# A change to a kernel

A Trainium2 kernel in raw Bass. Each change is traced through the code before it is run; then its result is given, and at the end why.

## The inputs

From the reference program:

~~~python
D_MODEL = 1024
BATCH = 1
SEQ = 512
DEPTH = 1
HEAD_DIM = 64
N_HEADS_A = 8
N_HEADS_B = 8
N_HEADS = N_HEADS_A + N_HEADS_B
D_A = N_HEADS_A * HEAD_DIM
D_B = N_HEADS_B * HEAD_DIM
D_MIX = D_A + D_B
N_IDX_HEADS = 4
IDX_DIM = 64
TOPK_MAX = 256
DIL_PATTERNS = ((128, 1), (512, 4), (2048, 16))
BLOCK = 128
N_BUCKETS = 32
MAX_DISTANCE = 128
EPS = 1e-6
SPLITS = (D_A, D_A, D_A, D_A, N_IDX_HEADS * IDX_DIM, IDX_DIM, N_IDX_HEADS, D_B, D_B, D_B, D_B)
D_IN = sum(SPLITS)
N_HEADS_2 = 8
N_KV = 2
GROUP = N_HEADS_2 // N_KV
ROT_DIM = HEAD_DIM // 4
ROPE_THETA = 500000.0
CMP_BLOCK = 32
CMP_STRIDE = 16
CMP_HIDDEN = 4 * HEAD_DIM
SEL_BLOCK = 64
SEL_TOPK = 16
WINDOW = 512
Q_BLOCK = 128
N_NSA_BRANCHES = 3
ATTN_WIDTH = N_HEADS_2 * HEAD_DIM
KV_WIDTH = N_KV * HEAD_DIM
POOL_WIDTH = 512
POOL_WINDOWS = (2, 4, 8, 16)
POOL_GROUP = POOL_WIDTH // len(POOL_WINDOWS)
D_FF = 4 * D_MODEL
IN_WIDTH = sum(IN_SIZES)
NEG_INF = -1e30
FORCE_SCORE = 1e4
_drawn_inputs = setup_inputs
def setup_inputs(seed=0):
    out = dict(first_inputs(seed))
    for name, value in second_inputs(seed + 1).items():
        if name != "x":
            out[name + "_2"] = value
    return out
def setup_inputs(seed=0):
    import zlib
    import numpy as np
    out = dict(_drawn_inputs(seed))
    spreads = {}
    factors = {'norm_gain': 5.57,
     'rel_bias': 6.114,
     'q_norm_a': 8.0,
     'k_norm_a': 8.0,
     'q_norm_b': 8.0,
     'k_norm_b': 8.0,
     'cmp_pe_k_2': 64.0,
     'cmp_pe_v_2': 64.0,
     'norm_mix_2': 8.0,
     'cmp_k_w1_2': 8.0,
     'cmp_k_w2_2': 8.0,
     'cmp_v_w1_2': 8.0,
     'cmp_v_w2_2': 8.0,
     'w_branch_attn_2': 8.0,
     'pool_scale_2': 25.301,
     'norm_mlp_2': 37.083}
    for name, (base, spread) in spreads.items():
        noise = np.random.default_rng([zlib.crc32(name.encode()), seed]).standard_normal(out[name].shape)
        drawn = base * np.exp(spread * noise) if base else spread * noise
        out[name] = __import__('jax').numpy.asarray(drawn.astype(out[name].dtype))
    for name, factor in factors.items():
        out[name] = (out[name] * factor).astype(out[name].dtype)
    return out
~~~

## The kernel

This version passes the check below. Parts that the changes do not touch are left out, as marked.

~~~python
from contextlib import ExitStack
import numpy as np
import concourse.bass as bass
from concourse import mybir
F32 = mybir.dt.float32
F32R = mybir.dt.float32r
ALU = mybir.AluOpType
ACT = mybir.ActivationFunctionType
AX = mybir.AxisListType
P = 128
S = 512
D = 1024
# ... lines 13 to 15 left out
NH = 8
# ... lines 17 to 36 left out
NCP = NC + 1
# ... lines 38 to 46 left out
UNIT = 1024
FIRST = IDX_HEADS * HD + HD + IDX_HEADS
RAW_UNITS, HI_UNITS = 5, 4
# ... lines 50 to 52 left out
NP = NF // 2
# ... lines 54 to 78 left out
    half = N_BUCKETS // 2
# ... lines 80 to 88 left out
    def cols(a, c, n, at=0, width=512):
# ... lines 90 to 116 left out
def build(nc, w, out):
# ... lines 118 to 125 left out
    steps1 = [(i, br, 2 * c + r) for br in ("b", "a") for c in range(4) for i in range(NT) for r in range(2)]
    steps2 = [(i, br, 2 * m + r) for i in range(NT) for m in range(NH // 2) for br in ("s", "w") for r in range(2)]
    combos = [t for t, (i, br, h) in enumerate(steps1) if br == "a" and i > 0]
    NS = len(steps1)
# ... lines 130 to 141 left out
    LOW1 = {1: F0 + 1, **{step // 2 * 2 + 2: u for step, u in HIGH1.items()}}
# ... lines 143 to 149 left out
    ROW_AT = {60: ((0, 0), (0, 1)), 62: ((0, 2),), 64: ((0, 3), (0, 4)), 66: ((0, 5),), 68: ((1, 0),)}
    PAIRS, GROUPS, VALUES = NS // 8, NS // 4, NS // 2
    ROUNDS = TOPK // 8 * (NT - 1)
    GB_HIGH = {9 * n + 7: unit_of[("gb", 6 + n)] for n in range(2)}
    BRANCH_HIGH = {59: 0, 62: 1}
    A1 = [("qi", 0), ("qi", 1), ("ki", 0)]
    LAST_ORDER = {g: (2, 3, 1, 0) if g == "va" else range(NT) for g in HEADED}
    A1 += [(g, i) for g in HEADED for i in LAST_ORDER[g]]
    A1_DENSE = len(A1)
    A1 += FILL1
    A2 = [(g, i) for g in ("kv2", "kwvg", "q2") for i in range(NT)]
    A2 += [("pool", g) for g in range(4)]
    A2 += [("rawk", 0), ("rawv", 0), ("hidk", 0), ("hidv", 0)]
    A2 += [("ga", e) for e in range(4)]
    A2 += [("kcmp", 0), ("vcmp", 0)]
    A2 += [tile for g in range(4) for tile in (("ga", 4 + g), ("pm", g))]
    A2 += [("gb", e) for e in range(2)]
    A2_DENSE = len(A2)
    A2 += FILL2
    A3 = [("ff", c) for c in range(DFF // P)]
    AT = {tile: n for n, tile in enumerate(A1 + A2 + A3)}
    BRANCH = [(0, 1), (1, 1), (0, 0), (1, 0)] + [(e, n) for e in range(2, KC) for n in (1, 0)]
# ... lines 172 to 178 stand in the diff
    T2 += [("kcT", 0)] + [("ec", n) for n in range(2)]
# ... lines 180 to 185 stand in the diff
        def sem(name):
            return ctx.enter_context(nc.semaphore(name))
        bank = [ctx.enter_context(nc.psum_tensor(f"bank{b}", [P, 512], F32)) for b in range(8)]
        x = sb("x", [P, NT, D])
        x_at = nc.sbuf_base - 4 * NT * D
        hT_at = nc.sbuf_base
        hT = sb("hT", [P, KC * 512])
        wring_at = nc.sbuf_base
        wring = sb("wring", [P, (RAW_UNITS + HI_UNITS) * UNIT + KC * S])
        consts = sb("consts", [P, C_END])
        junk_at = nc.sbuf_base
        junk = sb("junk", [P, D])
        small = sb("small", [P, V_END])
        stats = sb("stats", [P, 424])
        ARENA = 28932
        arena_at = nc.sbuf_base
        arena = sb("arena", [P, ARENA])
        used = [0]
        def region(n, at=None):
            if at is not None:
                return arena[:, at:at + n]
            used[0] += n
# ... lines 208 to 217 left out
        score_of = {i: xflat[:, r] for i, r in spans.items()}
# ... lines 219 to 234 left out
        logits1 = [xflat[:, at:at + P * (n // 2 + 1)] for n, at in enumerate(logits_at)]
# ... lines 236 to 284 left out
        places = {"x": x_at, "hT": hT_at, "wring": wring_at, "arena": arena_at, "junk": junk_at}
        def half(name, n, at):
            return nc.alloc_sbuf_tensor_at(name, [P, n], F32R, offset=places[at[0]] + 4 * at[1])
        h_tmp = {"h2": [qk1[:, 1, 3, m, :] for m in (0, 3)], "h3": ptmp}
        h_hi = half("h_hi", KC * S, ("hT", 0))
        h_lo = half("h_lo", KC * S, ("wring", (RAW_UNITS + HI_UNITS) * UNIT))
# ... lines 291 to 311 left out
        blk_part = lambda m, part: blk_pair[m].rearrange("p (j h n) -> p h j n", j=16, h=2)[:, part, :, :]
# ... lines 313 to 325 left out
        u_lo = [half(f"u_lo{n}", UNIT, ("wring", UNIT * n)) for n in range(RAW_UNITS)]
        u_hi = [half(f"u_hi{n}", UNIT, ("wring", UNIT * (RAW_UNITS + n))) for n in range(HI_UNITS)]
        branch_at = [2 * SLOT + UNIT * n for n in range(5)]
        br_lo = [half(f"br_lo{n}", UNIT, ("wring", branch_at[n])) for n in range(3)]
        br_hi = [half(f"br_hi{n}", UNIT, ("wring", branch_at[3 + n])) for n in range(2)]
# ... lines 331 to 333 left out
        qi_hi = half("qi_hi", 2 * S, ("arena", early_at + 8 * S))[:, :].rearrange("p (c s) -> p c s", c=2)
        qi_lo = half("qi_lo", 2 * S, ("arena", early_at))[:, :].rearrange("p (c s) -> p c s", c=2)
        ki_hi = half("ki_hi", S, ("arena", early_at + 10 * S))
        ki_lo = half("ki_lo", S, ("arena", early_at + 2 * S))
        qk1_half = half("qk1_half", 2 * 4 * 4 * S, ("arena", 0))[:, :].rearrange("p (b c m s) -> p b c m s", b=2, c=4, m=4)
        vb_half = half("vb_half", 4 * S, ("arena", v1_at))[:, :].rearrange("p (k n) -> p k n", n=S)
        zb_half = half("zb_half", 4 * S, ("arena", zT_at + 4 * S))[:, :].rearrange("p (k n) -> p k n", n=S)
        late_at = (0, UNIT * (RAW_UNITS + 2))
        late_raw = [wring[:, at:at + UNIT].rearrange("p (k n) -> p k n", n=S) for at in late_at]
        late_half = [half(f"late_half{n}", UNIT, ("wring", at))[:, :].rearrange("p (k n) -> p k n", n=S) for n, at in enumerate(late_at)]
        za_half = half("za_half", 2 * S, ("arena", zT_at))[:, :].rearrange("p (k n) -> p k n", n=S)
        sp_half = half("sp_half", 4 * S, ("arena", strips_at + 4 * S))[:, :].rearrange("p (k n) -> p k n", n=S)
        v1_at_of = {"vb": (v1_at, zT_at), "va": (v1_at + NT * 512, strips_at)}
        by_part = lambda a: a.rearrange("p (i h m d) -> p i h m d", i=2, h=NH, m=2)
        v1_both = {g: [by_part(half(f"{g}_both{n}", 4 * S, ("arena", at))[:, :]) for n, at in enumerate(places_of)]
                   for g, places_of in v1_at_of.items()}
        v1_raw = {g: [by_part(arena[:, at:at + 4 * S]) for at in places_of] for g, places_of in v1_at_of.items()}
        PT_AT = 2 * UNIT
        pt1_size = (3 * P, 7 * P)
        pt1_at = {}
        for n in (1, 0):
            for part in ("hi", "lo"):
                for r in range(2):
# ... lines 357 to 362 stand in the diff
        Q_HI, Q_LO, K_HI, K_LO = range(4)
        OUTS, MIX_HI, MIX_LO = Q_HI, Q_LO, K_HI
        mix_place = lambda k: (0, k - 4) if k >= 4 else (1, k)
        def wo_raw(n, k, count=1):
            if n == 0:
                return v1["vb"][:, k:k + count, :] if k < 4 else qk1[:, 0, k - 4:k - 4 + count, K_LO, :]
            return late_raw[k // 2][:, k % 2:k % 2 + count, :] if k < 4 else qk1[:, 0, k - 4:k - 4 + count, OUTS, :]
        def wo_low_of(n, k, count=1):
            if n == 0:
                return vb_half[:, k:k + count, :] if k < 4 else qk1_half[:, 0, k - 4:k - 4 + count, K_LO, :]
            return late_half[k // 2][:, k % 2:k % 2 + count, :] if k < 4 else qk1_half[:, 0, k - 4:k - 4 + count, OUTS, :]
        def wo_high_of(n, k, count=1):
            if n == 1 and k < 4:
                return sp_half[:, k:k + count, :]
            if n == 1:
                return za_half[:, k - 4:k - 3, :] if k < 6 else qk1_half[:, 1, 2:3, (K_LO, OUTS)[k % 2], :]
            return zb_half[:, k:k + count, :] if k < 4 else qk1_half[:, 1, (k - 4) // 2:(k - 4) // 2 + 1, (K_LO, OUTS)[k % 2], :]
        w2o_hi = [half(f"w2o_hi{n}", SLOT, ("arena", SLOT * n)) for n in range(2)]
        w2o_lo = [half(f"w2o_lo{n}", SLOT, ("wring", SLOT * n)) for n in range(2)]
        m_hi = [half(f"m_hi{k}", S, ("arena", 2 * SLOT + S * k if k < 6 else 26752 + S * (k - 6))) for k in range(KC)]
        m_lo = [half(f"m_lo{k}", S, ("arena", ga_at + S * k)) for k in range(KC)]
        unit_at = [16384, 18560, 18560 + 2 * D]
# ... lines 385 to 389 left out
        s_lo = [half(f"s_lo{n}", PAIR, ("wring", PAIR * n)) for n in range(PAIR_PLACES)]
        f_at = (("arena", 26752), ("hT", 0), ("hT", 2 * D), ("arena", 24704), ("arena", 27776))
        f_low_at = (("wring", 12288), ("hT", D), ("hT", 3 * D), ("arena", 24704 + D), ("junk", 0))
        f_hi = [half(f"f_hi{n}", D, at) for n, at in enumerate(f_at)]
        f_lo = [half(f"f_lo{n}", D, at) for n, at in enumerate(f_low_at)]
        f_sum = [wring[:, 12288:12288 + D], hT[:, D:2 * D], hT[:, 3 * D:4 * D], arena[:, 24704 + D:24704 + 2 * D], junk[:, 0:D]]
        f_place = lambda m: 4 if m == 1 else m % 4
        pair_place = lambda m: (m + 2) % PAIR_PLACES
        pair_raw = lambda m: wring[:, PAIR * pair_place(m):PAIR * (pair_place(m) + 1)]
        sum_raw = [(wring[:, SLOT + PAIR * n:SLOT + PAIR * n + D], wring[:, SLOT + PAIR * n + D:SLOT + PAIR * (n + 1)]) for n in range(2)]
        sum_raw += [(junk[:, 0:D], arena[:, 27776:27776 + D])]
        f1_at = (2 * SLOT, 2 * SLOT + PAIR, 0, PAIR)
        def f1_half(h):
            return wring[:, f1_at[h % 4]:f1_at[h % 4] + PAIR].rearrange("p (k n) -> p k n", k=KC)
        def f1_cols(h):
            return w["w_ff1_2"][:, 2 * P * h:2 * P * (h + 1)].rearrange("(k p) n -> p k n", p=P)
        sum_out = [wring[:, 12288:12288 + D], arena[:, 26752:26752 + D]]
        ff_pair = lambda j: ffT[:, 2 * j:2 * j + 2, :].rearrange("p c s -> p (c s)")
        def score_of1(u):
            i = steps1[u][0]
# ... lines 410 to 415 left out
        ident = consts[:, C_ID:C_ID + P]
# ... lines 417 to 473 left out
        t_full = sem("t_full")
        t_free = sem("t_free")
# ... lines 476 to 492 left out
        pv_done = sem("pv_done")
# ... lines 494 to 539 left out
        pt_hi_done = sem("pt_hi_done")
# ... lines 541 to 566 left out
        def slot(name, width=512):
            s = number[name] % RING
            return wring[:, s * SLOT:(s + 1) * SLOT].rearrange("p (k n) -> p k n", n=width)
# ... lines 570 to 586 left out
        def raw_free(u):
# ... lines 588 to 591 left out
            return unit_free(U2 - 1) if u == U2 + 3 else (r_full, R_BRANCH) if u == U2 + 4 else (pv_done, VALUES)
        def hi_free(u):
# ... lines 594 to 597 left out
            return unit_free(U2 - 1) if u == U2 + 2 else (r_full, R_BRANCH) if u == U2 + 3 else (pv_done, VALUES)
        def raw_unit(u):
            return wring[:, UNIT * raw_place(u):UNIT * raw_place(u) + unit_cols(u)]
# ... lines 601 to 605 left out
        def _(sp):
# ... lines 607 to 613 left out
            def load_branch(e):
# ... lines 615 to 617 left out
                for at, cols, width, view in branch[e]:
                    dst = wring[:, branch_at[e % 3] + at:branch_at[e % 3] + at + cols]
# ... lines 620 to 654 left out
            sp.wait_ge(pv_done, VALUES // 2)
# ... lines 656 to 666 left out
            for n, (name, parts) in enumerate(groups):
# ... lines 668 to 674 left out
                if name == "wo1":
                    sp.wait_ge(a_free, A1_END)
                    sp.wait_ge(t_full, TT[("pt", NS - 1)] + 1)
# ... lines 678 to 703 left out
                if name == "w2o1":
                    sp.wait_ge(pv_done, VALUES + NS)
# ... lines 706 to 713 left out
            def load_pair(j):
                if j < 2:
                    sp.wait_ge(*last_use("w2o1"))
                elif j == 2:
# ... lines 718 to 769 left out
        def _(pe):
# ... lines 771 to 776 left out
            def t_bank(tile):
                n = TT[tile]
                if n >= 2:
                    pe.wait_ge(t_free, n - 1)
                return bank[4 + n % 2]
# ... lines 782 to 791 left out
            def nat_unit(name, k, width=512, tiles=range(NT), behind=None):
                u = unit_of[(name, k)]
                pe.wait_ge(u_lo_done, u + 1)
                for i in tiles:
                    if k == 0:
# ... lines 797 to 799 left out
                        elif name == "kv2":
# ... lines 801 to 810 left out
                    elif i == tiles[-1] and NT - 1 in tiles:
# ... lines 812 to 824 left out
            def h_transposes(name, xn, base, tiles=range(NT)):
                for i in tiles:
                    pe.wait_ge(xn_done, base - NT + i + 1)
                    for c in range(2):
                        b = t_bank((name, i, c))
                        for k in range(4):
                            last = nc.tensor.transpose(b[:, k * P:(k + 1) * P],
                                                       xn[:, i % 2, (4 * c + k) * P:(4 * c + k + 1) * P], ident)
                        last.then_inc(t_full, 1)
            def turn_heads(g, i):
                pe.wait_ge(headed_done, NT * ("kb", "qb", "ka", "qa").index(g) + i + 1)
                b = t_bank(("qk", g, i))
                for c in range(4):
                    last = nc.tensor.transpose(b[:, c * P:(c + 1) * P], raws[i][:, c * P:(c + 1) * P], ident)
                last.then_inc(t_full, 1)
# ... lines 840 to 871 left out
            b = t_bank(("rsb", 0))
            for i in range(NT):
                last = mm(b[:, i * P:(i + 1) * P], ones, diag[i], start=True, stop=True)
            last.then_inc(t_full, 1)
# ... lines 876 to 890 left out
            def index_weights():
                pe.wait_ge(a_free, AT[("ki", 0)] + 1)
                b = t_bank(("wi", 0))
                for i in range(NT):
                    last = nc.tensor.transpose(b[:, i * IDX_HEADS:(i + 1) * IDX_HEADS], wiT[:, i * P:(i + 1) * P],
                                               ident[HD:HD + IDX_HEADS, HD:HD + IDX_HEADS])
                last.then_inc(t_full, 1)
            INDEX_AT = {1: (0, 2), 2: (0, 2), 3: (0, 1)}
            def behind_kb(k, i):
                if (k, i) == (0, 2):
                    index_weights()
                if k > 0 and i in INDEX_AT[k]:
                    index_products(k, INDEX_AT[k].index(i))
            for k in range(4):
                nat_unit("kb", k, tiles=(3, 0, 1, 2) if k == 0 else range(NT), behind=behind_kb)
            for g, done in zip(HEADED[1:], ("kb", "qb", None, "ka", "qa")):
                for k in range(4):
                    nat_unit(g, k, tiles=LAST_ORDER[g] if k == 3 else range(NT))
                    if done is not None and k in (1, 2):
                        turn_heads(done, 2 * k - 2)
                        turn_heads(done, 2 * k - 1)
            pe.wait_ge(a_free, AT[("va", 3)] + 1)
            def pair1(t, done):
                for n, (q, k) in enumerate(((Q_HI, K_HI), (Q_HI, K_LO), (Q_LO, K_HI))):
                    for u in (t, t + 1):
                        i, br, h = steps1[u]
                        m = "ba".index(br)
                        last = mm(score_of1(u), qk1_half[rows(h), m, h // 2, q, i * P:(i + 1) * P],
                                  qk1_half[rows(h), m, h // 2, k, 0:(i + 1) * P], start=(n == 0), stop=(n == 2))
                if done:
                    last.then_inc(s_full, done)
# ... lines 922 to 931 stand in the diff
                if n == 0 and r == 0:
                    pe.wait_ge(v2_lo_done, NT * (1 + o // 4))
                if r == 0 and q >= 2:
                    pe.wait_ge(o_free, q - 1)
                both = [(j, part) for j in range(end) for part in ("hi", "lo")]
                order = both[:-1] + [(end, "hi"), (end, "lo")] + both[-1:]
                for j, part in order:
                    first, cols = (0, P) if j == end else (P * (2 * (end - j) - 1), 2 * P)
                    at = 2 * P * (r + 1) - cols
                    last = mm(bank[6 + q % 2][:, at:at + cols], v1_both[g][j // 2][:, j % 2, h, :, :].rearrange("p m d -> p (m d)"),
                              pt1[n, part, r][:, first:first + cols], start=((j, part) == order[0]), stop=((j, part) == order[-1]))
                last.then_inc(pv_done, 1)
            def product1(b, i, n, j):
                k = MIXED[j]
                at, c = mix_place(k)
                return three(b, (wo_high_of(n, k)[:, 0, :], wo_low_of(n, k)[:, 0, :]), slice(0, 512),
                             (qk1_half[:, at, c, MIX_HI, :], qk1_half[:, at, c, MIX_LO, :]), slice(i * P, (i + 1) * P),
                             False, j == 0, j == KC - 1)
            def row1(n, j):
                k = MIXED[j]
                if j == 0:
                    pe.wait_ge(a_free, A1_END)
# ... lines 954 to 966 left out
            pe.wait_ge(t_free, TT[("qk", "qb", 3)] + 1)
            pe.wait_ge(rel_free, IDX_HEADS * (NT - 1))
            for t in range(0, NS + 6, 2):
                if t == HALF:
                    pe.wait_ge(t_free, TT[("qk", "qa", 3)] + 1)
                if t < NS:
# ... lines 973 to 977 left out
                    elif t % NH != 2:
# ... lines 979 to 1027 left out
            for n in range(4):
                if n == 2:
                    pe.wait_ge(rope_done, 1)
                for g in range(G2):
                    b = t_bank(("kv", n, g)) if n < 3 else bank[6 + g]
                    for i in range(NT):
                        last = nc.tensor.transpose(b[:, i * P:(i + 1) * P],
                                                   dup[:, n, i, g, :, :].rearrange("p r d -> p (r d)"), ident)
                    last.then_inc(t_full if n < 3 else side_full, 1)
                t_unit("pool", n)
            pe.wait_ge(t_free, TT[("kv", 1, G2 - 1)] + 1)
# ... lines 1039 to 1056 left out
            for c in range(4):
                if c >= 2:
                    pe.wait_ge(side_free, c - 1)
                b = t_bank(("q2", c)) if c < 2 else bank[4 + c]
                for i in range(NT):
                    last = nc.tensor.transpose(b[:, i * P:(i + 1) * P], q2[:, i * 512 + c * P:i * 512 + (c + 1) * P], ident)
                last.then_inc(t_full if c < 2 else side_full, 1)
# ... lines 1064 to 1079 left out
            for e in range(4, 8):
                if e == 7:
                    pe.wait_ge(kcn_done, 1)
                    b = t_bank(("kcT", 0))
                    for g in range(G2):
                        last = nc.tensor.transpose(b[:, g * NCP:g * NCP + NC], kcn[0:NC, g, :, :].rearrange("p r d -> p (r d)"),
                                                   ident[0:NC, 0:NC])
                    last.then_inc(t_full, 1)
# ... lines 1088 to 1092 left out
            pe.wait_ge(t_free, TT[("q2", 1)] + 1)
# ... lines 1094 to 1105 left out
            for n in range(2):
                pe.wait_ge(cp_done, n + 1)
                b = t_bank(("ec", n))
                for k in range(4):
                    last = nc.tensor.transpose(b[:, k * P:(k + 1) * P], ec[:, (4 * n + k) * P:(4 * n + k + 1) * P], ident)
                last.then_inc(t_full, 1)
            t_unit("gb", 2, range(GB2_FRONT))
            pe.wait_ge(a_free, AT[("vcmp", 0)] + 1)
            pe.wait_ge(t_free, TT[("ec", 1)] + 1)
# ... lines 1115 to 1133 left out
            def turn2(u):
                pe.wait_ge(scaled, NS + u + 1)
                b = t_bank(("pt", NS + u))
                for j in range(steps2[u][0] + 1):
                    last = nc.tensor.transpose(b[:, j * P:(j + 1) * P], logits2[u % 6][:, j * P:(j + 1) * P], ident)
                last.then_inc(t_full, 1)
            def value2(t):
                i, br, h = steps2[t]
                o, at, n = t // NH, t % NH // 4 * 256, t // 2 % 2
                pe.wait_ge(t_free, TT[("pt", NS + t + 1)] + 1)
# ... lines 1144 to 1148 left out
                for j in range(i + 1):
                    for part in (pt_hi, pt_lo):
                        last = mm(bank[6 + o % 2][:, at:at + 256], v2_both[:, "sw".index(br), j, h // GROUP, :, :].rearrange("p m d -> p (m d)"),
                                  part[n][:, 256 * j:256 * (j + 1)], start=(br == "s" and j == 0 and part is pt_hi),
                                  stop=(br == "w" and j == i and part is pt_lo))
                last.then_inc(pv_done, 2)
# ... lines 1155 to 1166 left out
            for t in range(0, NS + 6, 2):
                if t < NS:
# ... lines 1169 to 1173 left out
                    elif t % 4 == 0:
# ... lines 1175 to 1286 left out
        def _(act):
# ... lines 1288 to 1292 left out
            def take(tile):
# ... lines 1294 to 1300 left out
                elif kind == "ki":
# ... lines 1302 to 1304 left out
                elif kind in ("va", "vb"):
# ... lines 1306 to 1308 left out
                elif kind in ("kb", "qb", "ka", "qa"):
                    m = NT * ("kb", "qb", "ka", "qa").index(kind) + i
                    if m >= NT:
                        act.wait_ge(t_full, TT[("qk", "kb", 0)] + m - NT + 1)
# ... lines 1313 to 1316 left out
                elif kind == "kv2":
# ... lines 1318 to 1321 left out
                elif kind == "kwvg":
# ... lines 1323 to 1325 left out
                elif kind == "q2":
                    last = run(q2[:, i * 512:(i + 1) * 512], b[:, :], ACT.Copy)
                elif kind == "pool":
                    last = run(uT[:, i, :], b[:, :], ACT.Copy)
                elif kind in ("rawk", "rawv"):
# ... lines 1331 to 1333 left out
                elif kind == "hidk":
                    for c in range(2):
                        last = run(hidk[:, c, :, 0:NC], b[:, 64 * c:64 * c + G2 * NC].rearrange("p (g c) -> p g c", g=G2), ACT.Gelu_apprx_tanh)
                elif kind == "hidv":
# ... lines 1338 to 1341 left out
                elif kind == "kcmp":
                    src = b[0:NC, 0:G2 * HD].rearrange("p (g d) -> p g d", g=G2).unsqueeze(2).to_broadcast([NC, G2, 2, HD])
                    last = run(kcn[0:NC, :, :, :], src, ACT.Copy)
                elif kind == "vcmp":
# ... lines 1346 to 1348 left out
                elif kind == "gb" and i >= 2:
                    last = run(gbT[:, i, :], b[:, :], ACT.Copy)
                elif kind in ("ga", "gb"):
                    last = run((gaT if kind == "ga" else gbT)[:, i, :], b[:, :], ACT.Sigmoid)
                elif kind == "pm":
# ... lines 1354 to 1356 left out
                elif kind == "ff":
# ... lines 1358 to 1367 left out
            def head_root(g):
# ... lines 1369 to 1372 left out
                key = g[0] == "k"
                run(head_norm, squares_sum, ACT.Sqrt, scale=1.0 / HD if key else 1.0 / HD / SCALE ** 2,
                    bias=small[:, V_EPS:V_EPS + 1] if key else small[:, V_EPSQ:V_EPSQ + 1]).then_inc(head_root_done, 1)
            def head_high(g, i):
                n = TT[("qk", g, i)]
                act.wait_ge(t_full, n + 1)
# ... lines 1379 to 1393 left out
            def branch_high(e):
                act.wait_ge(branch_in[e % 3], 32 * (e // 3 + 1))
                if e == 2:
                    act.wait_ge(t_full, TT[("pt", NS + 59)] + 1)
                if e >= 3:
                    act.wait_ge(r_full, R_BRANCH + branch_last[e - 3] + 1)
                run(br_hi[e % 3][:, :], wring[:, branch_at[e % 3]:branch_at[e % 3] + UNIT], ACT.Copy).then_inc(br_hi_done, 1)
            def input_high(name, i):
                for c in range(2):
                    act.wait_ge(t_free, TT[(name, i, c)] + 1)
# ... lines 1404 to 1429 left out
            def block_high(m):
                act.wait_ge(t_free, TT[("kv", m, G2 - 1)] + 1)
                if m == 0:
                    act.wait_ge(t_full, TT[("kv", 1, G2 - 1)] + 1)
# ... lines 1434 to 1436 left out
            def dense(tile):
# ... lines 1438 to 1449 left out
                if tile == ("gb", 1):
                    for n in range(2):
                        k = TT[("ec", n)]
                        act.wait_ge(t_full, k + 1)
# ... lines 1454 to 1491 left out
                    head_root(g)
            def mixed_high(o, cols=slice(0, S)):
                act.wait_ge(gated_done, o + 1 + (o == PAIRS - 1 and cols.start > 0))
                at, c = mix_place(MIXED[o])
                run(qk1_half[:, at, c, MIX_HI, cols], zT[:, MIXED[o], cols], ACT.Copy).then_inc(mixed_hi_done, 1)
            def wo_high(m):
                n, k, count = WO[m]
                act.wait_ge(wo_in[2 * n + k // 4], 32 if n == 1 and k < 4 else 16)
                if m == 0:
                    act.wait_ge(mixed_lo_done, 4)
                if (n, k) == (0, 5):
                    act.wait_ge(gated_done, 5)
                if (n, k) == (0, 7):
                    act.wait_ge(gated_done, 6)
                if n == 1 and k in (4, 5):
                    act.wait_ge(mixed_lo_done, k + 1)
                if (n, k) == (1, 7):
                    act.wait_ge(gated_done, 7)
                if n == 1 and k < 4:
                    act.wait_ge(l_done, HALF + NH * (3 if k < 2 else 4))
                run(wo_high_of(n, k, count), wo_raw(n, k, count), ACT.Copy).then_inc(wo_hi_done, 1)
            def silu(tile):
# ... lines 1514 to 1519 stand in the diff
                k = TT[("pt", u)]
                act.wait_ge(t_full, k + 1)
                if o >= 1:
                    act.wait_ge(pv_done, 4 * (o - 1) + 2 * (i // 2) + r + 1)
                run(turned_place("hi", i, r), bank[4 + k % 2][:, 0:(i + 1) * P].rearrange("p (m s) -> p m s", s=P), ACT.Copy)\
                    .then_inc(pt_hi_done, 1)
            def low_rows_of(q):
                act.wait_ge(pv_done, 2 * q + 2)
                if q >= 1:
# ... lines 1529 to 1535 stand in the diff
                    exps(t, steps1, 0, den, logits1)
                    exps(t + 1, steps1, 0, den, logits1)
                if 10 <= t < NS and t % NH == 2:
                    low_rows_of(2 * ((t - 10) // NH))
                if t >= 14 and t % NH == 6:
                    low_rows_of(2 * ((t - 14) // NH) + 1)
                for u in (t, t + 1):
                    if u in SILU_AT:
                        for n in range(2):
                            silu(FILL1[2 * SILU_AT[u] + n])
                    if u in HIGH1:
                        high(HIGH1[u])
                    if u in WO_HIGH:
                        wo_high(WO_HIGH[u])
                if t - 2 in MIX_AT:
                    mixed_high(MIX_AT[t - 2])
                if t == NS:
                    low_rows_of(GROUPS - 2)
            mixed_high(7, slice(0, S // 2))
            for m in (8, 9):
                wo_high(m)
            low_rows_of(GROUPS - 1)
# ... lines 1558 to 1570 left out
            def split_high(m):
                if m == 2:
                    act.wait_ge(kc_lo_done, 10)
                if m < 4:
                    n = TT[("kv", 2, m)] if m < 2 else 0
                    act.wait_ge(*((t_full, n + 1) if m < 2 else (side_full, m - 1)))
                    run(kT2_hi[:, m, :], bank[4 + n % 2 if m < 2 else 4 + m][:, :], ACT.Copy).then_inc(qk2_hi_done, 1)
                else:
                    c = m - 4
                    n = TT[("q2", c)] if c < 2 else 0
                    act.wait_ge(*((t_full, n + 1) if c < 2 else (side_full, c + 1)))
                    run(q2T_hi[:, c, :], bank[4 + n % 2 if c < 2 else 4 + c][:, :], ACT.Copy, scale=SCALE).then_inc(qk2_hi_done, 1)
            for tile in A2[:A2_DENSE]:
# ... lines 1584 to 1600 left out
                if tile == ("ga", 7):
                    act.wait_ge(t_free, TT[("kcT", 0)] + 1)
# ... lines 1603 to 1631 left out
            def prob_high(u):
                n, r = u // 2 % 2, u % 2
                k = TT[("pt", NS + u)]
                blocks = steps2[u][0] + 1
                act.wait_ge(t_full, k + 1)
                if u >= 4:
                    act.wait_ge(pv_done, VALUES + 2 * (u // 2) - 2)
                run(pt_hi[n][:, :].rearrange("p (j r s) -> p j r s", r=2, s=P)[:, 0:blocks, r, :],
                    bank[4 + k % 2][:, 0:blocks * P].rearrange("p (j s) -> p j s", s=P), ACT.Copy).then_inc(pt_hi_done, 1)
            def low_rows(o):
                act.wait_ge(pv_done, VALUES + NH * (o + 1))
# ... lines 1643 to 1676 left out
            for e in range(KC):
# ... lines 1678 to 1680 left out
                run(w2o_hi[n][:, c], wring[:, SLOT * n:SLOT * (n + 1)][:, c], ACT.Copy).then_inc(w2o_hi_done, 1)
# ... lines 1682 to 1687 left out
            def unit_hi(m):
                if m % 2 == 0:
                    act.wait_ge(half_in[m // 2 % 4], 16 * (m // 8 + 1))
                if m == 2:
                    act.wait_ge(t_full, TT[("h3", NT - 1, 1)] + 1)
# ... lines 1693 to 1707 left out
            def place_free(m, side):
                if m >= 4:
                    act.wait_ge(pair_used, m - 3)
                elif side == "w":
                    act.wait_ge(a_full, AT[("ff", min(NF - 3 + m, NF - 1))] + 1)
                elif m > 0:
# ... lines 1714 to 1722 left out
            def side_high(m):
                if m != 1:
                    place_free(m, "f")
                f, hi, total = ff_pair(m % NP), f_hi[f_place(m)], f_sum[f_place(m)]
                if m < NP:
                    act.wait_ge(side_diff_done, m + 1)
                    run(hi[:, 0:512], f[:, 256:768], ACT.Copy)
                    run(hi[:, 512:D], total[:, 512:D], ACT.Copy).then_inc(f_hi_done, 1)
                else:
                    act.wait_ge(side_sum_done, NP + 2 * (m - NP) + 2)
                    run(hi[:, 0:512].rearrange("p (q s) -> p q s", q=2), f.rearrange("p (q s) -> p q s", q=4)[:, 0:4:3, :], ACT.Copy)
                    run(hi[:, 512:768], total[:, 512:768], ACT.Copy).then_inc(f_hi_done, 1)
# ... lines 1735 to 1783 left out
        def _(dve):
# ... lines 1785 to 1790 left out
            def norm(base, i, xn):
                dve.wait_ge(sq_done, base + i + 1)
                step(v.reciprocal(rs[:, base + i:base + i + 1], rs[:, base + i:base + i + 1]))
                if i >= 2:
                    dve.wait_ge(t_full, TT[("h2" if base == NT else "h3", i - 2, 1)] + 1)
# ... lines 1796 to 1807 left out
            def head_low(g, i):
                n = TT[("qk", g, i)]
# ... lines 1810 to 1812 left out
                hi, lo = (Q_HI, Q_LO) if g[0] == "q" else (K_HI, K_LO)
                v.scalar_tensor_tensor(place[:, :, lo, :], bank[4 + n % 2][:, :].rearrange("p (c s) -> p c s", c=4),
                                       small[:, gain:gain + 1], place[:, :, hi, :].bitcast(F32), ALU.mult, ALU.subtract).then_inc(t_free, 1)
# ... lines 1816 to 1820 left out
            def branch_low(e):
                dve.wait_ge(br_hi_done, e + 1)
                v.tensor_tensor(br_lo[e % 3][:, :], wring[:, branch_at[e % 3]:branch_at[e % 3] + UNIT],
                                br_hi[e % 3][:, :].bitcast(F32), ALU.subtract).then_inc(br_lo_done, 1)
            def take_halves(name, i, factor, lo):
                tmps = [h_tmp[name][c].rearrange("p (k s) -> p k s", k=4) for c in range(2)]
                for c in range(2):
                    n = TT[(name, i, c)]
                    if i > 0:
                        dve.wait_ge(h_lo_done, halves(name, i, c) - 1)
                    dve.wait_ge(t_full, n + 1)
                    by = zT[:, 4 * c:4 * c + 4, i * P:(i + 1) * P] if factor is None else \
                        small[:, factor + 4 * c:factor + 4 * c + 4].unsqueeze(2).to_broadcast([P, 4, P])
                    v.tensor_tensor(tmps[c], bank[4 + n % 2][:, :].rearrange("p (k s) -> p k s", k=4), by, ALU.mult).then_inc(t_free, 1)
                for c in range(2):
                    m = halves(name, i, c)
                    dve.wait_ge(h_hi_done, m + 1)
                    part = lambda t: t[:, :].rearrange("p (k s) -> p k s", k=KC)[:, 4 * c:4 * c + 4, i * P:(i + 1) * P]
                    v.tensor_tensor(part(lo), tmps[c], part(h_hi).bitcast(F32), ALU.subtract).then_inc(h_lo_done, 1)
# ... lines 1840 to 1862 left out
            for i in range(NT):
                v.tensor_scalar(diag[i], ident, rs[:, i:i + 1], None, ALU.mult).then_inc(diag_done, 1)
# ... lines 1865 to 1870 left out
            row_bank = bank[4 + TT[("rsb", 0)] % 2]
            dve.wait_ge(a_free, AT[("ki", 0)] + 1)
            dve.wait_ge(t_full, TT[("rsb", 0)] + 1)
            v.tensor_tensor(kiT, kiT, row_bank[:, :], ALU.mult).then_inc(ki_scaled, 1)
            v.tensor_copy(rs_row[0], row_bank[:, 0:3 * P])
            v.tensor_copy(rs_row[1], row_bank[:, 3 * P:S]).then_inc(t_free, 1)
# ... lines 1877 to 1879 left out
            dve.wait_ge(t_full, TT[("wi", 0)] + 1)
            by_tile = rs[:, 0:NT].unsqueeze(2).to_broadcast([P, NT, IDX_HEADS])
            v.tensor_tensor(wi, bank[4 + TT[("wi", 0)] % 2][:, 0:NT * IDX_HEADS].rearrange("p (i h) -> p i h", i=NT), by_tile, ALU.mult)\
                .then_inc(t_free, 1)
            dve.wait_ge(t_free, TT[("wi", 0)] + 1)
# ... lines 1885 to 1909 left out
                counts = per_slot[g]
                if done is not None:
                    for i in range(NT):
                        head_sum(done, i)
                low(unit_of[(g, 3)])
                if done is not None:
                    head_invert(done)
                search(counts[0])
                for k in range(3):
                    if g != "va":
                        low(unit_of[(g, k)] + HI_UNITS)
                    if done is not None and k > 0:
                        head_low(done, 2 * k - 2)
                        head_low(done, 2 * k - 1)
                    search(counts[k + 1])
            low(F0)
            def bias1(t):
                i, br, h = steps1[t]
                g = t // NH
                if g >= 2 and i == 0 and h % 2 == 0:
                    dve.wait_ge(strips_in[g % 2], 16 * (P // COPIES) * (g // 2))
                if br == "a" and i > 0:
                    c = combos.index(t)
# ... lines 1933 to 1938 stand in the diff
                dve.wait_ge(pt_hi_done, u + 1)
                v.tensor_tensor(turned_place("lo", i, h % 2), bank[4 + k % 2][:, 0:(i + 1) * P].rearrange("p (m s) -> p m s", s=P),
                                turned_place("hi", i, h % 2).bitcast(F32), ALU.subtract).then_inc(t_free, 1)
            def collect1(q):
                o, n = q // 2, q % 2
                dve.wait_ge(lo_rows_done, q + 1)
                for r in range(2):
                    cut = slice(2 * P * r, 2 * P * (r + 1))
                    last = v.tensor_tensor(qk1[r * HD:(r + 1) * HD, o // 4, o % 4, OUTS, 2 * P * n:2 * P * (n + 1)],
                                           bank[6 + q % 2][0:HD, cut], low_rows1[:, cut], ALU.add)
                last.then_inc(o_free, 1)
            def mix(o, cols=slice(0, S)):
                k = MIXED[o]
                dve.wait_ge(o_free, 2 * o + (1 if cols.stop < S else 2))
                dve.wait_ge(z_done, FILL1.index(("zb" if k >= 4 else "za", k % 4)) + 1)
                v.tensor_tensor(zT[:, k, cols], zT[:, k, cols], qk1[:, o // 4, o % 4, OUTS, cols], ALU.mult).then_inc(gated_done, 1)
            def gate_rows(tile):
                n = AT[tile]
                z = zT[:, (0 if tile[0] == "za" else 4) + tile[1], :]
                if tile == ("za", 0):
                    dve.wait_ge(pv_done, VALUES // 2)
                dve.wait_ge(a_full, n + 1)
                v.tensor_tensor(z[:, 0:3 * P], bank[n % 2][:, 0:3 * P], rs_row[0], ALU.mult)
# ... lines 1962 to 1973 left out
            def score1(u):
                n = (steps1[u][0] + 1) * P
                b = bias1(u)
                dve.wait_ge(s_full, u + 1)
                if u >= 8:
                    dve.wait_ge(t_full, TT[("pt", u - 8)] + 1)
                v.tensor_tensor_reduce(logits1[u % 8], score_of1(u), b, -1.0, BIG, ALU.add, ALU.min, negm[:, u:u + 1]).then_inc(l_done, 1)
            dve.wait_ge(strips_b_in, 16 * P // COPIES)
            for t in range(0, NS + 4, 2):
# ... lines 1983 to 1986 left out
                    v.reciprocal(den[:, t - 2:t], den[:, t - 2:t]).then_inc(rden_done, 1)
                if t < NS:
                    score1(t + 1)
                if t >= 12 and t % NH == 4:
                    collect1(2 * ((t - 12) // NH))
                if t >= 16 and t % NH == 0:
                    collect1(2 * ((t - 16) // NH) + 1)
                if t in MIX_AT:
                    mix(MIX_AT[t])
                if t == NS + 2:
                    collect1(GROUPS - 2)
                    mix(7, slice(0, S // 2))
                for tile in FILL1:
                    if GATE_AT[tile] in (t, t + 1):
                        gate_rows(tile)
                if t == 0:
                    for i in range(1, NT):
                        v.tensor_scalar(mask_of[i], score_of[i], TAKEN, NEG, ALU.not_equal, ALU.mult).then_inc(masks_done, 1)
                if t - 4 in MIX_AT:
                    mixed_low(MIX_AT[t - 4])
                for u in (t, t + 1):
                    if u in LOW1:
# ... lines 2009 to 2015 stand in the diff
            mixed_low(7, slice(0, S // 2))
            dve.wait_ge(wo_lo_done, 9)
            for m in (9, 10):
                wo_low(m)
            collect1(GROUPS - 1)
            mix(7, slice(S // 2, S))
            wo_low(11)
            mixed_low(7, slice(S // 2, S))
            for m in (12, 13):
                wo_low(m)
            for u in range(2):
                low(U2 + u)
            dve.wait_ge(x_in, 16 * NT)
            for i in range(NT):
                add_x(0, i, [0])
                if i >= 1:
                    take_halves("h2", i - 1, V_G2, h_lo)
                add_x(0, i, [1])
                norm(NT, i, xn2)
                if i == 0:
                    low(U2 + 2)
            take_halves("h2", NT - 1, V_G2, h_lo)
# ... lines 2038 to 2068 left out
            v.tensor_tensor(fold, ident[:, 0:G2 * NC], ident[:, G2 * NC:2 * G2 * NC], ALU.add).then_inc(kc_lo_done, 1)
            for c in range(4):
                hidden_low(0, c)
            for m in range(2):
                pe_at = (V_PEK, V_PEV)[m]
                for g in range(G2):
                    n = TT[("kv", m, g)]
                    dve.wait_ge(t_full, n + 1)
# ... lines 2077 to 2083 left out
                    last.then_inc(t_free, 1)
# ... lines 2085 to 2092 left out
            for m in range(4):
# ... lines 2094 to 2097 left out
                src = bank[4 + TT[("kv", 2, m)] % 2] if m < 2 else bank[4 + m]
                v.tensor_tensor(kT2_lo[:, m, :], src[:, :], kT2_hi[:, m, :].bitcast(F32), ALU.subtract)\
                    .then_inc(t_free if m < 2 else side_free, 1)
# ... lines 2101 to 2106 left out
            for c in range(4):
                dve.wait_ge(qk2_hi_done, 4 + c + 1)
                src = bank[4 + TT[("q2", c)] % 2] if c < 2 else bank[4 + c]
                v.scalar_tensor_tensor(q2T_lo[:, c, :], src[:, :], SCALE, q2T_hi[:, c, :].bitcast(F32), ALU.mult, ALU.subtract)\
                    .then_inc(t_free if c < 2 else side_free, 1)
# ... lines 2112 to 2132 left out
            n = TT[("kcT", 0)]
            dve.wait_ge(t_full, n + 1)
# ... lines 2135 to 2137 left out
            last.then_inc(t_free, 1)
# ... lines 2139 to 2160 left out
            for n in range(2):
                part = ec[:, 512 * n:512 * (n + 1)].rearrange("p (m c) -> p m c", c=NCP)
                v.tensor_tensor(part, part, cden[:, 16 * n:16 * (n + 1)].unsqueeze(2).to_broadcast([P, 16, NCP]), ALU.mult).then_inc(cp_done, 1)
            for n in range(2):
                k = TT[("ec", n)]
                dve.wait_ge(t_full, k + 1)
                dve.wait_ge(kc_hi_done, 13 + n)
                cut = slice(512 * n, 512 * n + 512)
                v.tensor_tensor(ecT_lo[:, cut], bank[4 + k % 2][:, :], ecT_hi[:, cut].bitcast(F32), ALU.subtract).then_inc(t_free, 1)
            def bias2(t):
                return strip0[:, (NT - 1 - steps2[t][0]) * P:S]
            def prob_low(u):
                n, r = u // 2 % 2, u % 2
                k = TT[("pt", NS + u)]
                blocks = steps2[u][0] + 1
                part = lambda a: a[n][:, :].rearrange("p (j r s) -> p j r s", r=2, s=P)[:, 0:blocks, r, :]
                dve.wait_ge(pt_hi_done, NS + u + 1)
                v.tensor_tensor(part(pt_lo), bank[4 + k % 2][:, 0:blocks * P].rearrange("p (j s) -> p j s", s=P),
                                part(pt_hi).bitcast(F32), ALU.subtract).then_inc(t_free, 1)
# ... lines 2180 to 2194 left out
            def attn_low(i):
                dve.wait_ge(at_hi_done, i + 1)
                part = lambda a: a[:, :].rearrange("p (k s) -> p k s", k=4)[:, :, i * P:(i + 1) * P]
                v.tensor_tensor(part(a_lo), attnT[:, :, i * P:(i + 1) * P], part(a_hi).bitcast(F32), ALU.subtract).then_inc(at_lo_done, 1)
            def last_low(g):
                dve.wait_ge(last_hi_done, g + 1)
                part = lambda a: a[:, :].rearrange("p (k s) -> p k s", k=4)[:, 2 * g:2 * g + 2, S - P:S]
                v.tensor_tensor(part(a_lo), attnT[:, 2 * g:2 * g + 2, S - P:S], part(a_hi).bitcast(F32), ALU.subtract).then_inc(last_lo_done, 1)
            dve.wait_ge(strip0_in, 16)
            def score2(u):
# ... lines 2205 to 2208 left out
                if u >= 6:
                    dve.wait_ge(t_full, TT[("pt", NS + u - 6)] + 1)
# ... lines 2211 to 2250 left out
            for e in range(KC):
# ... lines 2252 to 2260 left out
                v.tensor_tensor(w2o_lo[n][:, c], wring[:, SLOT * n:SLOT * (n + 1)][:, c], w2o_hi[n][:, c].bitcast(F32), ALU.subtract)\
# ... lines 2262 to 2286 left out
            def lows(m):
                f, hi, lo, total = ff_pair(m % NP), f_hi[f_place(m)], f_lo[f_place(m)], f_sum[f_place(m)]
# ... lines 2289 to 2292 left out
                if m < NP:
                    v.tensor_tensor(lo[:, 0:512], f[:, 256:768], hi[:, 0:512].bitcast(F32), ALU.subtract)
                    v.tensor_tensor(lo[:, 512:D], total[:, 512:D], hi[:, 512:D].bitcast(F32), ALU.subtract).then_inc(f_lo_done, 1)
                else:
                    by_side = lambda a: a.rearrange("p (q s) -> p q s", q=2)
                    v.tensor_tensor(by_side(lo[:, 0:512]), f.rearrange("p (q s) -> p q s", q=4)[:, 0:4:3, :], by_side(hi[:, 0:512]).bitcast(F32), ALU.subtract)
                    v.tensor_tensor(lo[:, 512:768], total[:, 512:768], hi[:, 512:768].bitcast(F32), ALU.subtract).then_inc(f_lo_done, 1)
# ... lines 2300 to 2365 left out
        def _(pool):
# ... lines 2367 to 2392 left out
            def value_low(g, i):
                pool.wait_ge(a_free, AT[(g, i)] + 1)
                hi, raw = v1_both[g][i // 2][:, i % 2, :, 0, :], v1_raw[g][i // 2][:, i % 2, :, 1, :]
                nc.gpsimd.tensor_tensor(v1_both[g][i // 2][:, i % 2, :, 1, :], raw, hi.bitcast(F32), ALU.subtract).then_inc(v2_lo_done, 1)
# ... lines 2397 to 2402 left out
            def combine(t):
                i, _, h = steps1[t]
# ... lines 2405 to 2419 left out
            for u in range(NS):
                if u % 2 == 0:
                    pool.wait_ge(rden_done, u // 2 + 1)
                g.tensor_scalar(logits1[u % 8], logits1[u % 8], den[:, u:u + 1], unit_factor, ALU.mult, ALU.mult).then_inc(scaled, 1)
# ... lines 2424 to 2463 left out
            for u, (i, br, h) in enumerate(steps2):
# ... lines 2465 to 2476 left out
                if u in (59, 61):
                    pool.wait_ge(br_hi_done, 1)
                    part = slice((u - 59) * 256, (u - 59) * 256 + 512)
                    g.tensor_tensor(br_lo[0][:, part], wring[:, branch_at[0]:branch_at[0] + UNIT][:, part], br_hi[0][:, part].bitcast(F32),
# ... lines 2481 to 2501 left out
            def side_sum(m):
                if m >= 4:
                    pool.wait_ge(pair_used, m - 3)
                elif m > 1:
# ... lines 2506 to 2542 left out
def kernel(**inputs):
    from concourse import bacc
    from concourse.bass_utils import run_bass_kernel_spmd
    a = {k: np.asarray(v) for k, v in inputs.items()}
# ... lines 2547 to 2564 left out
    w = {n: nc.dram_tensor(f"in_{n}", v.shape, F32, kind="ExternalInput").ap() for n, v in arrays.items()}
    out = nc.dram_tensor("out", (1, S, D), F32, kind="ExternalOutput").ap()
    build(nc, w, out)
    r = run_bass_kernel_spmd(nc, [{f"in_{n}": v for n, v in arrays.items()}], core_ids=[0])
    return r.results[0]["out"]
~~~

## The check

Each version is built for the chip and then run in the instruction-level simulator with its race detector on. The run must end, and the outputs must be finite and agree with the reference within bounds. A version can fail by a data race, a semaphore race, a deadlock, NaN or inf, wrong values, a read of memory that it has not written, or a refusal by the build. The simulator fills memory that was never written with NaN and refuses most reads of bytes that still belong to an earlier tile.

## Change 1, to the kernel above

~~~diff
--- before.py
+++ after.py
@@ -172,7 +172,7 @@
     branch_last = {e: max(BRANCH.index((e, 0)), BRANCH.index((e, 1))) for e in range(KC)}
     A1_END, A2_END = len(A1), len(A1) + len(A2)
     T1 = [("rsb", 0), ("wi", 0)] + [("qk", g, i) for g in ("kb", "qb", "ka", "qa") for i in range(NT)]
-    T1 += [("pt", u) for u in range(NS)]
+    T1 += [("pt", u) for u in range(NS) if steps1[u][0] >= 2 or u % 2 == 1]
     T2 = [("h2", i, c) for i in range(NT) for c in range(2)]
     T2 += [("kv", n, g) for n in range(3) for g in range(G2)]
     T2 += [("q2", c) for c in range(2)]
@@ -180,6 +180,7 @@
     T3 = [("pt", NS + u) for u in range(NS)]
     T3 += [("h3", i, c) for i in range(NT) for c in range(2)]
     TT = {tile: n for n, tile in enumerate(T1 + T2 + T3)}
+    TT.update({("pt", u): TT[("pt", u + 1)] for u in range(0, NS, 2) if steps1[u][0] < 2})
     with ExitStack() as ctx:
         def sb(name, shape):
             return ctx.enter_context(nc.sbuf_tensor(name, shape, F32))
@@ -357,6 +358,12 @@
                     pt1_at[n, part, r] = PT_AT + sum(pt1_size[key[0]] for key in pt1_at)
         assert sum(pt1_size[key[0]] for key in pt1_at) == 5 * UNIT
         pt1 = {key: half(f"pt1_{key[1]}{key[0]}{key[2]}", 2 * (2 * key[0] + 2) * P, ("wring", at)) for key, at in pt1_at.items()}
+        pt1_pair = {part: half(f"pt1_pair_{part}", 6 * P, ("wring", pt1_at[0, part, 0]))[:, :].rearrange("p (r m s) -> p r m s", r=2, s=P)
+                    for part in ("hi", "lo")}
+        def both_places(part, i):
+            return pt1_pair[part][:, :, 1:2, :] if i == 0 else pt1_pair[part][:, :, 0:3:2, :]
+        def pair_turned(k, i):
+            return bank[4 + k % 2][:, 0:2 * (i + 1) * P].rearrange("p (r m s) -> p r m s", r=2, s=P)
         def turned_place(part, i, r):
             view = pt1[i // 2, part, r][:, :].rearrange("p (m s) -> p m s", s=2 * P)
             return view[:, 0:i + 1, P * (1 - i % 2):P * (2 - i % 2)]
@@ -922,10 +929,11 @@
             def turn1(u):
                 i = steps1[u][0]
                 pe.wait_ge(scaled, u + 1)
-                b = t_bank(("pt", u))
+                b, at = t_bank(("pt", u)), (i + 1) * P * (u % 2) if i < 2 else 0
                 for j in range(i + 1):
-                    last = nc.tensor.transpose(b[:, (i - j) * P:(i - j + 1) * P], logits1[u % 8][:, j * P:(j + 1) * P], ident)
-                last.then_inc(t_full, 1)
+                    last = nc.tensor.transpose(b[:, at + (i - j) * P:at + (i - j + 1) * P], logits1[u % 8][:, j * P:(j + 1) * P], ident)
+                if i >= 2 or u % 2 == 1:
+                    last.then_inc(t_full, 1)
             def value1(o, n, r):
                 g, h, q, end = "v" + "ba"[o // 4], 2 * (o % 4) + r, 2 * o + n, 2 * n + 1
                 pe.wait_ge(t_free, TT[("pt", NH * o + 2 * end + r)] + 1)
@@ -1514,6 +1522,13 @@
                 act.wait_ge(a_free, AT[tile] + 1)
                 z = zT[:, (0 if tile[0] == "za" else 4) + tile[1], :]
                 run(z, z, ACT.Silu).then_inc(z_done, 1)
+            def turned_high_pair(u):
+                i, o = steps1[u][0], u // NH
+                k = TT[("pt", u)]
+                act.wait_ge(t_full, k + 1)
+                if o >= 1:
+                    act.wait_ge(pv_done, 4 * (o - 1) + 2)
+                run(both_places("hi", i), pair_turned(k, i), ACT.Copy).then_inc(pt_hi_done, 2)
             def turned_high(u):
                 i, _, h = steps1[u]
                 o, r = u // NH, h % 2
@@ -1529,7 +1544,9 @@
                     act.wait_ge(o_free, q)
                 run(low_rows1, bank[6 + q % 2][HD:P, :], ACT.Copy).then_inc(lo_rows_done, 1)
             for t in range(0, NS + 4, 2):
-                if t >= 4:
+                if t >= 4 and steps1[t - 4][0] < 2:
+                    turned_high_pair(t - 4)
+                elif t >= 4:
                     turned_high(t - 4)
                     turned_high(t - 3)
                 if t < NS:
@@ -1933,6 +1950,11 @@
                     dve.wait_ge(combo_done, c + 1)
                     return combo[c % 2][:, 0:(i + 1) * P]
                 return strips[:, 4 + 2 * (g % 2) + h % 2, (NT - 1 - i) * P:S]
+            def turned_low_pair(u):
+                i = steps1[u][0]
+                dve.wait_ge(pt_hi_done, u + 2)
+                v.tensor_tensor(both_places("lo", i), pair_turned(TT[("pt", u)], i), both_places("hi", i).bitcast(F32), ALU.subtract)\
+                    .then_inc(t_free, 1)
             def turned_low(u):
                 i, _, h = steps1[u]
                 k = TT[("pt", u)]
@@ -2009,7 +2031,9 @@
                         low(LOW1[u])
                     if WO_HIGH.get(u - 2, 5) < 5:
                         wo_low(WO_HIGH[u - 2])
-                if t >= 4:
+                if t >= 4 and steps1[t - 4][0] < 2:
+                    turned_low_pair(t - 4)
+                elif t >= 4:
                     turned_low(t - 4)
                     turned_low(t - 3)
             mixed_low(6)
~~~

### Trace

1. Hunks in order.
   - `T1`: `pt` entries only for `i >= 2` or odd `u`. It touches the numbering behind `t_full`, `t_free` and the bank `4 + n % 2`.
   - `TT.update`: an even `u` with `i < 2` shares its odd neighbour's number.
   - `pt1_pair`, `both_places`, `pair_turned`: a 6P-wide F32R view on the `n = 0` part of `pt1` in `wring`, and a PSUM view.
   - `turn1`: column offset `at`; `t_full` is incremented only on the odd step of a pair.
   - `turned_high_pair`: one ACT copy, `pt_hi_done` +2, waits on `t_full` and `pv_done`.
   - ACT loop: chooses pair or single calls.
   - `turned_low_pair`: one DVE subtract, `t_free` +1.
   - DVE loop: the same choice.

2. Numbering. `steps1` nests branch, c, i, r, so `u % 8 = 2i + r` and `o = u // 8`. Before the `pt` tiles stand `rsb`, `wi` and 16 `qk` tiles, numbers 0 to 17. Each group of eight steps now has six tiles: 18+6o for i=0, 19+6o for i=1, 20 and 21+6o for i=2, 22 and 23+6o for i=3. Group 0 is 18..23, group 3 is 36..41, group 7 is 60..65. The length of `T1` falls from 82 to 66. Both are even, so every T2 and T3 tile keeps its bank. `TT` is built before the update, and `u + 1` is odd and hence a key, so no lookup fails.

3. Do the increments match the numbers? `turn1` increments `t_full` at u=1 (tile 18), 3 (19), 4, 5, 6, 7: six per group. On the DVE side `turned_low_pair(0)` and `(2)` add one each, and four `turned_low` add four: six. After phase 1 both stand at 66, and the first `h2` tile has number 66. Waits elsewhere are written through `TT`, such as `TT[("pt", NS - 1)] + 1` at `wo1`. `pt_hi_done` gains 2+2+1+1+1+1 = 8 per group, 64 in all, so `NS + u + 1` in `prob_low` still fits.

4. PSUM layout. For i=1, u=2 has `at = 0` and writes columns 0..2P; u=3 has `at = 2P` and writes 2P..4P, the end of the 512-column bank. For i=0, u=0 writes 0..P and u=1 writes P..2P. Block j lands at `i - j`. `pair_turned` reads `0:2 * (i + 1) * P` as (r, m, s), with r=2 and m=i+1, which matches. Could the second transpose spoil the first one's data? The Trainium skill's page on PSUM says that `first_mm` clears the bits and not the data; the columns are disjoint and nothing accumulates over them. Closed.

5. SBUF layout. `pt1_at` is filled in the order n=1 then 0, part, r, with 3P for each `n = 0` place, so r=1 lies exactly 3P after r=0 of the same part. In the old view i=1 uses columns 0..P and 2P..3P, and i=0 uses P..2P. `both_places` gives m=1 for i=0 and m=0,2 for i=1, in a (2, 3, P) split: the same bytes. The low pair ends at the end of the five units (2·7P+2·7P+4·3P = 40P = 5120 words). `value1` with n=0 reads 0..P for j=1 and P..3P for j=0, all written by the pair calls. Closed by `first, cols`.

6. Operands. ACT copies PSUM to SBUF, with output dims r, m, s of steps 3P, 2P, 1: three free dims. The printed `kcn[0:NC, :, :, :]` copy also has three. The DVE `tensor_tensor` has one PSUM input, one SBUF input and an SBUF output, each at most three free dims; the Trainium skill's scalar-operand page describes that layout as three 3-D patterns. Only one input comes from PSUM. Shapes agree at [P, 2, i+1, P].

7. Is the F32R alias a question for the build? `pt1[0, ...]` is now written as `pt1_pair_hi` or `pt1_pair_lo` and read by the matmul under the `pt1_...` name. The bytes are written as F32R by both engines. Other printed halves, such as those in `wo_high_of`, are written and read under one name. The Trainium skill does not say whether a build check follows names or bytes, so this stays a residual risk and not a finding.

8. Bank reuse on PE. `t_bank` waits `t_free >= n - 1`, meaning tile n-2 is finished. Tile 24 (u=8, 9) waits for 23, so tile 22 (u=6) has been subtracted. u=9 repeats that wait with the same n and bank. Tile 25 (u=10, 11) waits for 24, so tile 23 (u=7). Tile 26 (u=12) waits for the i=0 pair. Does ACT still read the bank then? DVE frees only after `pt_hi_done`, which follows the ACT copy. A matmul and a reader never share bank 4 or 5 here. Closed.

9. Reader waits. At u=0 ACT waits `t_full >= 19`, met by u=1's last transpose; the page on TensorE states that matmuls complete in program order, so u=0's blocks are in as well. DVE at u=0 waits `pt_hi_done >= 2`, at u=2 for 4, then at u=4 for 5. At u=56, the first pair of group 7, the ACT copies have given 56, and the wait is for 58. Closed.

10. Overwriting of `pt1`. The old code waited `4(o-1) + r + 1` for i<2. The pair waits `4 * (o - 1) + 2`, the larger of the two, covering both n=0 products of the previous group: for o=1 the value is 2, after `value1(0,0,0)` and `(0,0,1)`. Those products waited on `t_free`, so DVE's reads of the high part ended too. The low write follows `pt_hi_done`. Within a group i=0 and i=1 use disjoint columns. For o=0 neither version has a `pv_done` wait, and the bytes are the same.

11. `logits1` reuse. `score1(8)` waits `TT[("pt", 0)] + 1 = 19`, after both u=0 and u=1 are transposed: a stronger wait than slot 0 needs. Can it stall for ever? `turn1(1)` needs `scaled >= 2`, which needs `rden_done >= 1`; DVE issues that at t=2, well before t=8. At u=60, i=2, the wait concerns u=52, a tile of its own. Closed.

12. `value1(o, 0, 0)` now waits through `TT[8o+2]`, which is the pair's number, so `turn1(8o+3)` must come before it on PE. Could it come after? The exact calls are left out. The loop goes in steps of two; ACT handles u=2, 3 at t=6 and reads the products' rows at t=10 (`low_rows_of(0)` waits `pv_done >= 2`). A product between the two members of a pair would break the pairing visible on the other engines. No printed line shows it.

13. Looser gating. `turn1(8o+2)` no longer waits for 8o's subtract, but it touches the other bank and its own `logits1` slots after `scaled`. `pair1` writes the score places; its waits are left out, and nothing printed ties them to a `pt` tile. At t=HALF the wait uses a `qk` tile, unchanged. The `wo1` load still waits for the last transpose. Closed as far as printed.

14. Weighing. Counts, bank parity, columns and bytes agree in all trips. The riskiest access is the ACT write over both r places, closed by `4 * (o - 1) + 2` against the order of the n=0 products. What remains is the alias name at build and the left-out PE call order. The forecast is a pass.

Verdict before the run: it passes the check (chance of passing: 82 in 100).

### Result

The version read memory that it had not written, or went out of bounds.

~~~text
RuntimeError: Attempt to read data for sbuf tensor pt1_hi00_118 (id: 83) accessed memory that's potentially conflicting with
  - pt1_pair_hi_122 (line 288, 
~~~

## Trying a fix

Step 7 names the fault. The refused read is `value1`'s of `pt1_hi00_118` (id 83: hi, n=0, r=0); `pt1_pair_hi_122`, written by the pair copy, holds those bytes. The message is cut after "line 288,". The three other n=0 places need the same single owner.

~~~diff
--- before.py
+++ after.py
@@ -358,7 +358,8 @@
                     pt1_at[n, part, r] = PT_AT + sum(pt1_size[key[0]] for key in pt1_at)
         assert sum(pt1_size[key[0]] for key in pt1_at) == 5 * UNIT
-        pt1 = {key: half(f"pt1_{key[1]}{key[0]}{key[2]}", 2 * (2 * key[0] + 2) * P, ("wring", at)) for key, at in pt1_at.items()}
-        pt1_pair = {part: half(f"pt1_pair_{part}", 6 * P, ("wring", pt1_at[0, part, 0]))[:, :].rearrange("p (r m s) -> p r m s", r=2, s=P)
-                    for part in ("hi", "lo")}
+        pt1_flat = {part: half(f"pt1_pair_{part}", 6 * P, ("wring", pt1_at[0, part, 0]))[:, :] for part in ("hi", "lo")}
+        pt1 = {key: half(f"pt1_{key[1]}{key[0]}{key[2]}", 2 * (2 * key[0] + 2) * P, ("wring", at)) if key[0]
+               else pt1_flat[key[1]][:, 3 * P * key[2]:3 * P * (key[2] + 1)] for key, at in pt1_at.items()}
+        pt1_pair = {part: flat.rearrange("p (r m s) -> p r m s", r=2, s=P) for part, flat in pt1_flat.items()}
         def both_places(part, i):
             return pt1_pair[part][:, :, 1:2, :] if i == 0 else pt1_pair[part][:, :, 0:3:2, :]
~~~

`value1` now reads the n=0 places through slices of the tensors that the pair calls write, high and low alike. Its columns end at 3P, inside each slice, and the addresses stay. `turned_place` could not split a 3P slice by 2P, but it is now called only for i of 2 or 3. No count changes. A left-out use of `pt1` or a later race that the refusal hid is the remaining risk, so a pass is likely. Chance of passing: 87 in 100.

The patched version passed the check.

The pass confirms that the check accepts one owner for the n=0 bytes and that the left-out call order bears the pairing; the patched version was not run on a chip. The patch only quiets the check: addresses, instructions and waits are those of the failing version. It gives up no part of the change and adds no order. That `value1` made the refused read is inferred from its being the printed reader.

## Why change 1 failed

The deciding rule stands in the check's own text: most reads of bytes that still belong to an earlier tile are refused. Here the pair copy wrote the bytes through `pt1_pair_hi`, and the refused read came through `pt1_hi00`. Before the change `turned_place` wrote through the same `pt1` entries that `value1` reads. The order was sound: `value1` waits on `t_free` for the pair's tile, DVE gives that only after `pt_hi_done`, and the patched version met no race with the same waits. So only the checker objects; a chip addresses bytes (not run).

The trace in hindsight. Step 7 found the place and let it go: "this stays a residual risk and not a finding". It asked whether a build check follows names, but the check's own text says that the simulator refuses most reads of bytes that still belong to an earlier tile.

The step had already set the writer's name beside the name under which `value1` reads, and had noticed that other printed halves keep one name. Holding that against the check's text would have shown the fault before the run.

Step 5 closed on equal bytes, which answers the chip's question and not the checker's. Step 14 ranked the order of the ACT write first and forecast a pass, although the alias was the fault.

To carry over. When a change writes through a new `alloc_sbuf_tensor_at` tensor over existing bytes, list every reader of what it writes and check that it reads through that same tensor; equal addresses and correct waits alone do not satisfy this simulator. Slicing both views from one allocation meets this rule, and the waits are still needed for order.
